# A change to a kernel

A Trainium2 kernel in raw Bass. Each change is traced through the code before it is run; then its result is given, and at the end why.

## The inputs

From the reference program:

~~~python
D_MODEL = 1024
BATCH = 1
SEQ = 256
DEPTH = 2
CTX_LEN = 256
GRID_W = 64
MLA_HEADS = 8
QK_NOPE_DIM = 64
QK_ROPE_DIM = 32
QK_HEAD_DIM = QK_NOPE_DIM + QK_ROPE_DIM
V_HEAD_DIM = 64
Q_LORA_RANK = 256
KV_LORA_RANK = 128
MLA_OUT = MLA_HEADS * V_HEAD_DIM
CONV_DIM = 512
CONV_K = 3
IN_SPLITS = [Q_LORA_RANK,
             Q_LORA_RANK + KV_LORA_RANK,
             Q_LORA_RANK + KV_LORA_RANK + QK_ROPE_DIM,
             Q_LORA_RANK + KV_LORA_RANK + QK_ROPE_DIM + CONV_DIM,
             Q_LORA_RANK + KV_LORA_RANK + QK_ROPE_DIM + 2 * CONV_DIM]
D_IN = Q_LORA_RANK + KV_LORA_RANK + QK_ROPE_DIM + 3 * CONV_DIM
KV_COL_START = Q_LORA_RANK
KV_COL_END = Q_LORA_RANK + KV_LORA_RANK + QK_ROPE_DIM
MIX_WIDTH = MLA_OUT + CONV_DIM
D_FF = 2816
N_MOD = 9
ROPE_BASE = 10000.0
EPS = 1e-6
Q_BLOCK = 128
ATTN_SCALE = 1.0 / math.sqrt(QK_HEAD_DIM)
HEAD_DIM = 64
ROPE_THETA = 10000.0
NEG_INF = -1e30
NA_HEADS = 8
NA_WIN_H = 8
NA_WIN_W = 16
DIFF_HEADS = 4
SWA_BLOCK = 128
def setup_inputs(seed=0):
    out = dict(first_inputs(seed))
    for name, value in second_inputs(seed + 1).items():
        if name != "x":
            out[name + "_2"] = value
    return out
def setup_inputs(seed=0):
    import zlib
    import numpy as np
    out = dict(_drawn_inputs(seed))
    spreads = {}
    factors = {'ctx': 3.274,
     'b_ada': 2.979,
     'q_norm_w': 8.0,
     'kv_norm_w': 8.0,
     'norm1_g_2': 5.319,
     'norm2_g_2': 4.097,
     'na_rpb_2': 8.0,
     'diff_lambda_2': 4.436,
     'diff_subln_g_2': 4.998,
     'swa_sink_2': 8.0}
    for name, (base, spread) in spreads.items():
        noise = np.random.default_rng([zlib.crc32(name.encode()), seed]).standard_normal(out[name].shape)
        drawn = base * np.exp(spread * noise) if base else spread * noise
        out[name] = __import__('jax').numpy.asarray(drawn.astype(out[name].dtype))
    for name, factor in factors.items():
        out[name] = (out[name] * factor).astype(out[name].dtype)
    return out
~~~

## The kernel

This version passes the check below. Parts that the changes do not touch are left out, as marked.

~~~python
from contextlib import ExitStack
import concourse.bass as bass
import numpy as np
from concourse import mybir
F32 = mybir.dt.float32
U32 = mybir.dt.uint32
ALU = mybir.AluOpType
ACT = mybir.ActivationFunctionType
AX = mybir.AxisListType.X
P = 128
D = 1024
KC = D // P
TL, TC = 256, 256
T = TL + TC
LAT, CTX = slice(0, TL), slice(TL, T)
EPS = 1e-6
FF = 2816
FC = FF // P
FH = FC // 2
HEADS = 8
QK, NOPE, ROPE, VD = 96, 64, 32, 64
QRANK, KVRANK = 256, 128
# ... lines 23 to 28 stand in the diff
DIFF_H = 4
SWA_Q, SWA_KV, WINDOW = 16, 4, 128
PH, NKEYS, TOPK = 8, 128, 16
HP = 2 * PH
LAM_INIT = 0.2
NEG = -1e30
LOWEST = -3.4028234663852886e38
SLOTS = 8
UNIT = 2048
BANKS = 8
WORK = 22016
def param_layout():
    sizes = dict(
        norm_w=2 * 3 * KC, b_ada=2 * MOD1 * KC, b_mod=2 * MOD2 * KC, cond1=KC * 2, cond2=KC * 2,
        q_norm=2 * 2, kv_norm=2, conv_w=2 * 3 * CC, final1=KC, norm1=2 * KC, norm2=2 * KC, final2=KC,
        lam=4 * HD, subln=1, sink=SWA_Q, bias=NA_H * 6 * GRID,
        cos1=TL, sin1=TL, cos2=TL, sin2=TL, near=GRID, band=2 * TL, ident=P, iota=P)
    at, out = 0, {}
    for name, n in sizes.items():
        out[name] = (at, n)
# ... lines 49 to 57 stand in the diff
        out += ffn(l, 2)
    peer = lambda l: [(f"peer_q_{l}", 8, UNIT), (f"peer_keys_{l}", 1, UNIT), (f"experts_{l}", P, UNIT)]
    out += [("even_in", 12, UNIT), ("even_v", 4, UNIT), ("even_out", 4, UNIT)] + peer(0)
    out += [("odd_in", 10, UNIT), ("odd_v", 1, UNIT), ("odd_out", 4, UNIT)] + peer(1)
    return out
# ... lines 63 to 66 left out
class Plan:
    def __init__(self):
        self.panel0, self.unit0, self.loads = {}, {}, []
        self.panels = self.units = 0
        sizes = {name: (n, w) for name, n, w in streams()}
        def stage(name, panels, *uses):
            self.panel0[name] = self.panels
            for stream, last in uses:
                n, w = sizes[stream]
                assert len(last) == n, (stream, n, len(last))
                self.unit0[stream] = self.units
# ... lines 78 to 93 stand in the diff
                          (f"ukv_{l}", [46]), (f"out_{l}", out4(47)))
        stage("final1", 1)
        for l, name in ((0, "even"), (1, "odd")):
            nt = (T if l == 0 else TL) // P
            stage(f"{name}_norm", 1)
# ... lines 99 to 108 left out
class Steps:
    def __init__(self, eng, sem):
        self.eng, self.sem, self.n = eng, sem, 0
    def count(self, ins):
        ins.then_inc(self.sem, 1)
        self.n += 1
    def wait(self):
        self.eng.wait_ge(self.sem, self.n)
# ... lines 117 to 119 left out
def wait_for(eng, sem, value):
    if value > 0:
        eng.wait_ge(sem, value)
def spread(ap, axis, n):
    ap = ap.unsqueeze(axis)
    return ap.to_broadcast([n if i == axis else s for i, s in enumerate(ap.shape)])
def build(nc, d, out_dram, stop=None):
    plan = Plan()
    lay, n_params = param_layout()
    with ExitStack() as ctx:
        sb = lambda name, shape: ctx.enter_context(nc.sbuf_tensor(name, shape, F32))
        sem = lambda name: ctx.enter_context(nc.semaphore(name))
        ring = sb("weight_ring", [P, SLOTS, UNIT])
        x = sb("x", [P, KC, T])
        h = sb("h", [P, KC, T])
# ... lines 135 to 142 stand in the diff
        ones = sb("ones", [P, P])
        eps = sb("eps", [P, 1])
        small = sb("small", [P, 64])
        ps = [ctx.enter_context(nc.psum_tensor(f"bank{b}", [P, 512], F32)) for b in range(BANKS)]
        gates_dram = nc.dram_tensor("gates", [P, P, T], F32, kind="Internal").ap()
        def param(name, **dims):
            at, n = lay[name]
            v = params[:, at:at + n]
            if dims:
                names = list(dims)
                v = v.rearrange(f"p ({' '.join(names)}) -> p {' '.join(names)}", **dims)
            return v
        def scratch():
            at = [0]
            def take(*shape):
                n = int(np.prod(shape))
                v = work[:, at[0]:at[0] + n]
                at[0] += n
                assert at[0] <= WORK, at[0]
                if len(shape) > 1:
                    names = "abcd"[:len(shape)]
                    v = v.rearrange(f"p ({' '.join(names)}) -> p {' '.join(names)}", **dict(zip(names, shape)))
                return v
            return take
        tile_picks = param("bias")[:, 0:3 * P].rearrange("p (a t) -> p a t", a=3)
        ident, iota = param("ident"), param("iota")
        neg_lam, lam_tmp, sub_gain = small[:, 0:1], small[:, 1:8], small[:, 8:9]
        row_max, neg_max, row_sum, row_inv = (small[:, 16 + 4 * i:20 + 4 * i] for i in range(4))
        routed = work[:, WORK - 3 * T:].rearrange("p (a t) -> p a t", a=3)
        ones_ready, lam_sums, lam_exps = sem("ones_ready"), sem("lam_sums"), sem("lam_exps")
        params_loaded, x_loaded, ctx2_loaded = sem("params_loaded"), sem("x_loaded"), sem("ctx2_loaded")
        slot_full = [sem(f"slot_full{s}") for s in range(SLOTS)]
# ... lines 175 to 181 stand in the diff
        lora_ready, conv_input, conv_ready = sem("lora_ready"), sem("conv_input"), sem("conv_ready")
        scores_done, max_ready, exp_done = sem("scores_done"), sem("max_ready"), sem("exp_done")
        probs_ready, probs_turned, turned_copied = sem("probs_ready"), sem("probs_turned"), sem("turned_copied")
        outs_done, out_copied = sem("outs_done"), sem("out_copied")
        keys_scored, picks_ready = sem("keys_scored"), sem("picks_ready")
        softmax_in, softmax_out, routed_copied = sem("softmax_in"), sem("softmax_out"), sem("routed_copied")
        first_ready, second_ready = sem("first_ready"), sem("second_ready")
        second_begun, tile_ready, gates_done, gates_copied = sem("second_begun"), sem("tile_ready"), sem("gates_done"), sem("gates_copied")
        gates_stored = [sem(f"gates_stored{b}") for b in range(2)]
        gates_loaded = [sem(f"gates_loaded{b}") for b in range(2)]
        hidden_done, gelu_ready, hidden_ready, acc_added = (
            sem("hidden_done"), sem("gelu_ready"), sem("hidden_ready"), sem("acc_added"))
        result_ready, out_stored = sem("result_ready"), sem("out_stored")
# ... lines 195 to 205 stand in the diff
            stages.append(("norm", f"norm1_{l}", dict(t=T, gain=gain1[:, l, 0], shift=m1(0))))
            stages.append(("ffn", f"ffn1_{l}", dict(t=T, n=1, l=l, gate=gate1[:, l, 0])))
            stages.append(("norm", f"norm2_{l}", dict(t=T, gain=gain1[:, l, 1], shift=m1(3))))
# ... lines 209 to 214 stand in the diff
            last = TL if l == 1 else T
            stages.append(("norm", f"{name}_norm", dict(t=T, gain=gain2[:, l, 0], shift=m2(0))))
            stages.append((name, name, dict(t=last, gate=m2(2))))
            stages.append(("norm", f"peer_norm_{l}", dict(t=last, gain=gain2[:, l, 1], shift=m2(3))))
            stages.append(("peer", f"peer_{l}", dict(t=last, l=l, gate=m2(5))))
        stages.append(("final", "final2", dict(gain=param("final2"))))
        if stop is not None:
            stages = stages[:stop]
# ... lines 223 to 229 stand in the diff
        shared_at = 4 * 520 + 2 * 4 * TL + 4 * TL
        mla_q, mla_k = take(HEADS, T), take(HEADS, T)
        mla_v = take(4, CONV)
        mla_gb = take(CC, T)
        mla_u = take(CC, T)
# ... lines 235 to 242 left out
        take = after_shared()
# ... lines 244 to 248 left out
        take = after_shared()
        sw_q, sw_k, sw_v = take(8, TL), take(2, T), take(4, 256)
        biased_odd = take(4, 520)
        take = scratch()
# ... lines 253 to 261 left out
        take = scratch()
# ... lines 263 to 265 left out
        take = scratch()
# ... lines 267 to 273 left out
        def job(q, k, nk, v, dv, row, dst, scale, prep=None, width=None, first=True, last=True, lam=False):
# ... lines 275 to 312 left out
        for kind, name, s in stages:
            if kind == "mix":
                job_lists[name] = mla_jobs(s["t"])
            elif kind == "even":
                job_lists[name] = even_jobs()
            elif kind == "odd":
                job_lists[name] = odd_jobs()
        at = {}
# ... lines 321 to 334 stand in the diff
                counts["lora"] += 2
                counts["conv"] += 1
                counts["free"] += 47
            if kind == "even":
                counts["square"] += 4
# ... lines 340 to 358 left out
        def _(sp):
            sp.dma_start(params[:], d["params"]).then_inc(params_loaded, 16)
# ... lines 361 to 363 left out
            names = [name for _, name, _ in stages]
            for name, stream, n, w, last in plan.loads:
                if name not in names:
                    break
                u0 = len(freed)
# ... lines 369 to 375 stand in the diff
                    load(u, (u0 + u) % SLOTS, d[stream][u])
                if whole > 1:
                    step = last[SLOTS] - last[0]
                    assert all(last[u + SLOTS] - last[u] == step for u in range((whole - 1) * SLOTS))
                    with sp.Fori(0, whole - 1) as i:
                        for j in range(SLOTS):
                            sp.wait_ge(panel_done, i * step + last[j])
                            load(j, (u0 + j) % SLOTS,
                                 d[stream][bass.ds(i * SLOTS + (SLOTS + j), 1)].rearrange("a p n -> p (a n)"))
                for u in range(SLOTS * whole, n):
                    sp.wait_ge(panel_done, freed[u0 + u - SLOTS])
# ... lines 387 to 389 left out
            else:
                sp.wait_ge(passed["dve"], len(stages))
            sp.dma_start(out_dram, h[:, :, LAT]).then_inc(out_stored, 16)
            sp.wait_ge(out_stored, 16)
        def barrier(eng, me, k):
            eng.drain().then_inc(passed[me], 1)
# ... lines 396 to 401 stand in the diff
            def full(u, more=0):
                pe.wait_ge(slot_full[u % SLOTS], more * 16 + 16 * (u // SLOTS + 1))
            def block_of(u, j, width=P):
                return ring[:, u % SLOTS, j * width:(j + 1) * width]
            def panel(bank, u, j0, src, cols, n=KC):
# ... lines 407 to 434 stand in the diff
                    i = mm(ps[bank][:, 0:cols], ones[:], src, start=k == 0, stop=k == len(srcs) - 1)
                i.then_inc(panel_done, 1)
            def norm_stage(name, s):
                t = s.get("t", TL)
                sum_squares(0, [h[:, kc, 0:t] for kc in range(KC)], t, at[name]["square"])
# ... lines 440 to 456 stand in the diff
                    for j in range(4):
                        pe.wait_ge(ffn_added, i * 4 + (o0 + j + 1))
                        for half in range(2):
                            u = u0 + 2 * j + half
                            full(u, i)
                            for k in range(FH):
                                kc = half * FH + k
                                o = mm(ps[j][:, 0:t], block_of(u, k), ffn_hidden[:, kc, 0:t], start=kc == 0, stop=kc == FC - 1)
                        o.then_inc(panel_done, 1)
            def out_product(name, stream, t, first):
                u0 = plan.unit0[stream]
# ... lines 468 to 472 left out
            def attention(name):
                jobs, m0, n0 = job_lists[name], at[name]["tile"], at[name]["job"]
                o0 = at[name]["out"]
                def scores(n):
                    for t in range(2):
# ... lines 478 to 480 left out
                        mm(ps[m % 4][:, 0:j["nk"]], j["q"][t], j["k"], start=True, stop=True).then_inc(scores_done, 1)
# ... lines 482 to 509 left out
            def projections(name, u0, specs, f0, p=0):
                seen = -1
                for u, j0, n, src, cols in specs:
                    pe.wait_ge(bank_free, f0 + p - 3)
# ... lines 514 to 519 left out
            def value_rows(u0, units, width, f0, p):
                pe.wait_ge(bank_free, f0 + p)
                per = UNIT // width
                for kc in range(KC):
# ... lines 524 to 526 left out
                    for tt in range(4):
                        i = mm(ps[(p + tt) % BANKS][:, 0:width], h[:, kc, tt * P:tt * P + P], block_of(u, kc % per, width),
                               start=kc == 0, stop=kc == KC - 1)
                        if kc == KC - 1:
                            i.then_inc(panel_done, 1)
                return p + 4
            def mix_stage(name, s):
                l, t, f0, q0 = s["l"], s["t"], at[name]["free"], at[name]["square"]
                u0 = plan.unit0[f"in_{l}"]
                p = projections(name, u0, [(0, 0, KC, h, t), (0, KC, KC, h, t), (1, 0, KC, h, T), (1, KC, KC, h, T),
                                           (2, 0, KC, h, T)] + [(3 + c // 2, (c % 2) * KC, KC, h, t) for c in range(CC)], f0)
                pe.wait_ge(bank_free, f0 + p - 3)
                sum_squares(p % BANKS, [mla_sq[:, c, 0:t] for c in range(2)], t, q0)
                pe.wait_ge(bank_free, f0 + p - 2)
# ... lines 541 to 547 left out
                for hd in range(HEADS):
                    pe.wait_ge(bank_free, f0 + p - 3)
                    mm(ps[p % BANKS][0:NOPE, :], ring[:, u % SLOTS, hd * NOPE:(hd + 1) * NOPE], mla_ckv,
                       start=True, stop=True).then_inc(panel_done, 1)
                    p += 1
                for tt in range(4):
                    pe.wait_ge(bank_free, f0 + p - 3)
                    mm(ps[p % BANKS][:, 0:CONV], mla_ckv[:, tt * P:tt * P + P], ring[:, u % SLOTS, CONV:2 * CONV],
                       start=True, stop=True).then_inc(panel_done, 1)
                    p += 1
                pe.wait_ge(bank_free, f0 + p + 4 - 4)
# ... lines 559 to 562 left out
            def even_stage(name, s):
                f0 = at[name]["free"]
                u0 = plan.unit0["even_in"]
# ... lines 566 to 570 left out
                pe.wait_ge(bank_free, f0 + p)
# ... lines 572 to 576 left out
            def odd_stage(name, s):
                f0 = at[name]["free"]
# ... lines 579 to 582 left out
                pe.wait_ge(bank_free, f0 + p)
# ... lines 584 to 586 left out
            def peer_stage(name, s):
                l, t, f0 = s["l"], s["t"], at[name]["free"]
                nt, t0 = t // P, at[name]["ptile"]
                projections(name, plan.unit0[f"peer_q_{l}"], [(c // 2, (c % 2) * KC, KC, h, t) for c in range(HP)], f0)
                pe.wait_ge(bank_free, f0 + 16)
                u = plan.unit0[f"peer_keys_{l}"]
                full(u)
                def key_scores(tt):
                    if tt:
                        pe.wait_ge(keys_scored, 4 * (t0 + tt))
                    for b in range(4):
# ... lines 598 to 600 left out
                        i.then_inc(panel_done, 1)
                key_scores(0)
                for tt in range(nt):
# ... lines 604 to 610 left out
                    i.then_inc(panel_done, 1)
# ... lines 612 to 624 left out
                u0 = plan.unit0[f"experts_{l}"]
# ... lines 626 to 632 left out
                def down(g, n):
                    pe.wait_ge(hidden_ready, n * GROUP + (h0 + 4 + GROUP))
                    for dc in range(KC):
                        pe.wait_ge(acc_added, n * KC + (a0 + dc + 1))
# ... lines 637 to 639 left out
                        o.then_inc(panel_done, 1)
                rounds = P // SLOTS
# ... lines 642 to 649 left out
                        up(0, i + 1, i * SLOTS + SLOTS)
                    down(1, i * 2 + 1)
                with pe.Fori(0, rounds - 1) as i:
                    one_round(i, False)
# ... lines 654 to 660 stand in the diff
                barrier(pe, "pe", i)
        @block.scalar
        def _(act):
            A = nc.scalar.activation
            def norm_stage(name, s):
# ... lines 666 to 668 left out
                for kc in range(KC):
                    A(h[:, kc, 0:t], x[:, kc, 0:t], ACT.Square).then_inc(squares_ready, 1)
                act.wait_ge(panel_done, plan.panel0[name] + 1)
                A(work[:, 0:t], ps[0][:, 0:t], ACT.Sqrt, bias=eps[:, 0:1], scale=1.0 / D).then_inc(root_ready, 1)
                if "shift" in s:
                    for kc in range(KC):
                        act.wait_ge(scaled_ready, at[name]["scaled"] + kc + 1)
                        for half in range(t // TL):
                            c = slice(half * TL, half * TL + TL)
                            A(h[:, kc, c], h[:, kc, c], ACT.Identity, bias=s["shift"][:, kc, half:half + 1],
                              scale=s["gain"][:, kc, half:half + 1])
                if name == "final1":
                    act.wait_ge(ctx2_loaded, 16)
# ... lines 682 to 694 stand in the diff
                def exps(n):
                    j = jobs[n]
                    src = biased_odd if name == "odd" else biased
                    for t in range(2):
# ... lines 699 to 718 left out
            def root(name, k, dst, panel, bank, cols, width):
                act.wait_ge(panel_done, plan.panel0[name] + panel + 1)
                A(dst, ps[bank][:, 0:cols], ACT.Sqrt, bias=eps[:, 0:1], scale=1.0 / width).then_inc(root_ready, 1)
            def mix_stage(name, s):
                t, f0 = s["t"], at[name]["free"]
                for c, (src, cols, p) in enumerate(((mla_cq[:, 0], t, 0), (mla_cq[:, 1], t, 1), (mla_ckv, T, 2))):
                    act.wait_ge(bank_free, f0 + p + 1)
                    A(mla_sq[:, c, 0:cols], src[:, 0:cols], ACT.Square).then_inc(squares_ready, 1)
# ... lines 727 to 729 left out
            def even_stage(name, s):
# ... lines 731 to 733 left out
                for hd in range(DIFF_H):
                    A(sub_sq[:, hd, :], h[:, 4 + hd, :], ACT.Square).then_inc(squares_ready, 1)
# ... lines 736 to 739 left out
            def peer_stage(name, s):
                t, t0, p0 = s["t"], at[name]["ptile"], plan.panel0[name]
                nt = t // P
                for tt in range(nt):
                    if tt:
                        act.wait_ge(picks_ready, t0 + tt)
                    for b in range(4):
                        act.wait_ge(panel_done, p0 + 16 + keys_panel(tt) + b + 1)
                        A(sc[:, 4 * b:4 * b + 4, :].rearrange("p a b -> p (a b)"), ps[b][:, :], ACT.Copy).then_inc(keys_scored, 1)
                    act.wait_ge(softmax_in, t0 + tt + 1)
                    A(soft, soft, ACT.Exp).then_inc(softmax_out, 1)
                    act.wait_ge(panel_done, p0 + 16 + picks_panel(tt, nt) + 1)
# ... lines 752 to 754 left out
                with act.Fori(0, nt) as i:
                    for half in range(2):
                        act.wait_ge(gates_stored[half], i * 16 + 16 * (t0 + 1))
# ... lines 758 to 762 left out
                        act.wait_ge(gates_copied, i * 32 + (8 + g0 + 16 * half + 16))
                        act.dma_start(gates_dram[:, :, bass.ds(i * P + half * 64, 64)].rearrange("f s t -> s f t"),
                                      gate_tile[:, half]).then_inc(gates_stored[half], 16)
                for half in range(2):
                    act.wait_ge(gates_stored[half], 16 * (t0 + nt + 1))
                h0 = at[name]["peer"] * P
                with act.Fori(0, P // 4) as i:
                    for j in range(4):
                        act.wait_ge(hidden_done, i * 4 + (h0 + j + 1))
                        act.wait_ge(hidden_ready, i * 4 + (h0 + j + 1))
                        A(gelu_out[:, j, 0:t], ps[j][:, 0:t], ACT.Gelu).then_inc(gelu_ready, 1)
            act.wait_ge(params_loaded, 16)
            for k in range(2):
                A(cond[:, k], param(f"cond{k + 1}", a=KC, b=2), ACT.Silu).then_inc(cond_ready, 1)
# ... lines 777 to 785 stand in the diff
                barrier(act, "act", i)
        @block.vector
        def _(dve):
# ... lines 789 to 815 stand in the diff
                                               spread(param(w, l=2, c=KC)[:, l], 2, 2), ALU.add, ALU.mult)
                dve.wait_ge(lam_exps, 1)
                link(V.tensor_tensor(lam_tmp[:, 4:5], lam_tmp[:, 3:4], lam_tmp[:, 2:3], ALU.subtract))
                V.tensor_scalar(neg_lam, lam_tmp[:, 4:5], -LAM_INIT, None, ALU.add)
# ... lines 820 to 822 left out
            def norm_stage(name, s):
# ... lines 824 to 827 left out
                if "shift" in s:
                    for kc in range(KC):
                        V.tensor_tensor(h[:, kc, 0:t], x[:, kc, 0:t], r, ALU.mult).then_inc(scaled_ready, 1)
                else:
                    dst = x if name == "final1" else h
                    for kc in range(KC):
                        V.scalar_tensor_tensor(dst[:, kc, 0:t], x[:, kc, 0:t], s["gain"][:, kc:kc + 1], r,
                                               ALU.mult, ALU.mult).then_inc(scaled_ready, 1)
# ... lines 836 to 838 left out
            def add_to_x(src_bank, gate, kc, t):
                for half in range(t // TL):
                    c = slice(half * TL, half * TL + TL)
                    i = V.scalar_tensor_tensor(x[:, kc, c], ps[src_bank][:, c], gate[:, kc, half:half + 1], x[:, kc, c],
                                               ALU.mult, ALU.add)
# ... lines 844 to 860 stand in the diff
                o0 = at[name]["out"]
                src = biased_odd if name == "odd" else biased
                def maxima(n):
                    j = jobs[n]
                    for t in range(2):
# ... lines 866 to 870 left out
                        if j["prep"]:
                            kind, hd = j["prep"]
                            if kind == "na":
                                add = param("bias", h=NA_H, i=6, c=GRID)[:, hd, 2 - 2 * t:6 - 2 * t, :].rearrange("p i c -> p (i c)")
                            else:
                                add = param("band", a=2, b=TL)[:, t]
# ... lines 877 to 881 left out
                        V.tensor_scalar(neg_max[:, k:k + 1], row_max[:, k:k + 1], -scale, None, ALU.mult).then_inc(max_ready, 1)
# ... lines 883 to 895 left out
                def out_copy(n):
                    j = jobs[n]
                    if j["last"]:
                        o = o0 + sum(k["last"] for k in jobs[:n])
                        dve.wait_ge(outs_done, at[name]["job"] + n + 1)
                        V.tensor_copy(j["dst"], ps[6 + o % 2][j["row"]:j["row"] + j["dv"], 0:TL]).then_inc(out_copied, 1)
# ... lines 902 to 915 left out
            def arrived(name, p):
                dve.wait_ge(panel_done, plan.panel0[name] + p + 1)
            def mix_stage(name, s):
# ... lines 919 to 921 left out
                for p, (dst, cols) in enumerate(((mla_cq[:, 0], t), (mla_cq[:, 1], t), (mla_ckv, T))):
                    arrived(name, p)
                    V.tensor_copy(dst[:, 0:cols], ps[p][:, 0:cols]).then_inc(bank_free, 1)
                arrived(name, 3)
                steps.count(V.tensor_copy(mla_kpe[pe_rows, CTX], ps[3][pe_rows, CTX]))
                V.tensor_tensor(rope_a[pe_rows, 0], ps[3][pe_rows, LAT], cos[pe_rows, :], ALU.mult).then_inc(bank_free, 1)
# ... lines 928 to 930 left out
                V.tensor_tensor(mla_kpe[pe_rows, LAT], rope_a[pe_rows, 0], rope_b[pe_rows, 0], ALU.add).then_inc(bank_free, 1)
# ... lines 932 to 948 left out
                for c in range(CC):
# ... lines 950 to 953 left out
                    V.tensor_tensor(mla_u[:, c, 0:t], mla_gc[:, 0:t], ps[(12 + 2 * c) % BANKS][:, 0:t], ALU.mult).then_inc(bank_free, 1)
# ... lines 955 to 974 left out
            def rotated_chunks(name, p, dst, chunks, ctx_too):
                for c in range(chunks):
# ... lines 977 to 980 left out
                    rope(dst[:, c, LAT], name, p, slice(0, P), param("cos2"), param("sin2")).then_inc(bank_free, 2)
                    p += 2
                return p
            def copied_panels(name, p, dsts):
                for dst in dsts:
                    arrived(name, p)
                    V.tensor_copy(dst, ps[p % BANKS][:, 0:dst.shape[1]]).then_inc(bank_free, 1)
# ... lines 988 to 1013 left out
            def peer_stage(name, s):
                l, t, t0, p0 = s["l"], s["t"], at[name]["ptile"], plan.panel0[name]
                nt = t // P
                copied_panels(name, 0, [pq[:, c, 0:t] for c in range(HP)])
                for tt in range(nt):
# ... lines 1019 to 1063 left out
                    V.tensor_tensor(picks[:, 2], soft, spread(soft_inv, 2, TOPK), ALU.mult).then_inc(picks_ready, 1)
# ... lines 1065 to 1067 left out
                with dve.Fori(0, nt) as i:
                    dve.wait_ge(second_ready, i * n_sub + (s0 + 1))
                    dve.wait_ge(first_ready, i * n_sub + (s0 + 1))
                    V.tensor_copy(tile_picks, routed[:, :, bass.ds(i * P, P)]).then_inc(tile_ready, 1)
# ... lines 1072 to 1080 left out
                for half in range(2):
                    dve.wait_ge(gates_stored[half], 16 * (t0 + nt + 1))
                link(V.memset(acc[:, :, :], 0.0))
                q0 = p0 + 16 + 5 * nt
                def hide(j, n, more):
                    g = j // GROUP
                    if j % GROUP == 0:
                        dve.wait_ge(gates_loaded[g], more * 16 + 16 * (b0 * 16 + 1))
# ... lines 1089 to 1091 left out
                def add(n):
                    dve.wait_ge(acc_added, n * KC + (a0 + 4))
                    for dc in range(KC):
                        dve.wait_ge(panel_done, n * KC + (q0 + dc + 1))
                        V.tensor_tensor(acc[:, dc, 0:t], acc[:, dc, 0:t], ps[4 + dc % 4][:, 0:t], ALU.add).then_inc(acc_added, 1)
                rounds = P // SLOTS
# ... lines 1098 to 1111 left out
                for kc in range(KC):
                    for half in range(t // TL):
                        c = slice(half * TL, half * TL + TL)
                        V.scalar_tensor_tensor(x[:, kc, c], acc[:, kc, c], s["gate"][:, kc, half:half + 1], x[:, kc, c], ALU.mult, ALU.add)
            dve.wait_ge(params_loaded, 16)
# ... lines 1117 to 1123 stand in the diff
            V.memset(gain1[:, 0, 0], 0.0).then_inc(hidden_ready, 4)
            V.memset(gain1[:, 0, 1], 0.0).then_inc(acc_added, 4)
# ... lines 1126 to 1132 stand in the diff
                barrier(dve, "dve", i)
        @block.gpsimd
        def _(pool):
            G = nc.gpsimd
            steps = Steps(pool, pool_step)
            def mix_stage(name, s):
                l, t = s["l"], s["t"]
                w = param("conv_w", l=2, k=3, c=CC)[:, l]
                pool.wait_ge(panel_done, plan.panel0[name] + 19)
# ... lines 1142 to 1158 left out
            def peer_stage(name, s):
# ... lines 1160 to 1170 left out
                for half in range(2):
                    pool.wait_ge(gates_stored[half], 16 * (t0 + nt + 1))
# ... lines 1173 to 1180 left out
            none = lambda name, s: None
# ... lines 1182 to 1200 left out
def lay_out(a):
    def pairs(w):
        k, m = w.shape
        return w.reshape(k // P, P, m // 2 // P, 2, P).transpose(2, 1, 3, 0, 4).reshape(m // 2 // P, P, -1)
    def feature(v):
        v = np.asarray(v)
        return np.moveaxis(v.reshape(*v.shape[:-1], -1, P), -1, 0).reshape(P, -1)
    def tokens(v):
        return v.reshape(TL, KC, P).transpose(2, 1, 0)
# ... lines 1210 to 1222 stand in the diff
        chunk = lambda c: conv0 + c * P + np.arange(P)
        low = n_kv - NOPE + np.arange(P)
        turned_low = low.copy()
        turned_low[NOPE:QK] = turned_columns(n_kv, ROPE // 4)
# ... lines 1227 to 1278 left out
    dc = np.arange(GRID)[None, None, :] - col[:, None, None] + GRID - 1
# ... lines 1280 to 1288 left out
    lay, n = param_layout()
    packed = np.zeros((P, n), np.float32)
    for name, (at, size) in lay.items():
# ... lines 1292 to 1305 left out
~~~

## The check

Each version is built for the chip and then run in the instruction-level simulator with its race detector on. The run must end, and the outputs must be finite and agree with the reference within bounds. A version can fail by a data race, a semaphore race, a deadlock, NaN or inf, wrong values, a read of memory that it has not written, or a refusal by the build. The simulator fills memory that was never written with NaN and refuses most reads of bytes that still belong to an earlier tile. The race detector takes semaphore waits and drains, with what follows from them, as order. Queue order serves between TensorE's matmuls and transposes, except in the row-tile case below; on another engine it does not order a compute instruction's write after an earlier compute instruction's read, whatever the distance. It also counts as data races, when nothing orders them, two engines on one PSUM bank and 32-partition quadrant, reads included; two matmuls from different row tiles of one tiling mode into one bank and quadrant; and two Pool instructions in which different Q7 cores both read or both write the same 16 partitions, the cores being counted from each operand's start partition. A wait on an engine's compute instruction covers its earlier compute instructions. Most reads of SBUF or PSUM bytes last written under another tensor's name are refused, padding included.

## Change 1, to the kernel above

~~~diff
--- before.py
+++ after.py
@@ -23,6 +23,13 @@
 CONV = 512
 CC = CONV // P
 MOD1, MOD2 = 9, 6
+TILES = 4
+COLS = 512
+PER_ROUND = TILES * COLS // P
+MODS = 2 * (MOD1 + MOD2) * KC
+ROUNDS = MODS // PER_ROUND
+EARLY = [0, 1, 2, 3, 4, 13, 14]
+BESIDE = {"ffn1_0": [5, 6], "ffn2_0": [7, 8], "ffn1_1": [9, 10], "ffn2_1": [11, 12]}
 GRID = 64
 NA_H, NA_W = 8, 16
 HD = 64
@@ -49,9 +56,8 @@
         at += n
     return out, at
 def streams():
-    ffn = lambda l, n: [(f"ffn{n}_in_{l}", FC, UNIT), (f"ffn{n}_out_{l}", 2 * KC, FH * P)]
-    out = [(f"ada_{l}", MOD1 * KC // 2, UNIT) for l in range(2)]
-    out += [(f"mod_{l}", MOD2 * KC // 2, UNIT) for l in range(2)]
+    ffn = lambda l, n: [(f"ffn{n}_in_{l}", FC + KC * len(BESIDE[f"ffn{n}_{l}"]), UNIT), (f"ffn{n}_out_{l}", 2 * KC, FH * P)]
+    out = [("mods", KC * len(EARLY), UNIT)]
     for l in range(2):
         out += ffn(l, 1)
         out += [(f"in_{l}", 9, UNIT), (f"uq_{l}", 2, UNIT), (f"ukv_{l}", 1, D), (f"out_{l}", 4, UNIT)]
@@ -78,16 +84,21 @@
                 self.loads.append((name, stream, n, w, [self.panels + p + 1 for p in last]))
                 self.units += n
             self.panels += panels
-        for l in range(2):
-            stage(f"mod1_{l}", 9, (f"ada_{l}", [u // 4 for u in range(36)]))
-        for l in range(2):
-            stage(f"mod2_{l}", 6, (f"mod_{l}", [u // 4 for u in range(24)]))
+        stage("mods", len(EARLY), ("mods", [u // KC for u in range(KC * len(EARLY))]))
+        paired = KC * len(BESIDE["ffn1_0"])
+        in_last = []
+        for f in range(FC):
+            rounds_before = min(f // KC, paired // KC)
+            in_last.append(2 * f + 1 + rounds_before)
+            if f < paired:
+                in_last.append(2 * (f + 1) + f // KC)
+        n_in = 2 * FC + paired // KC
         out4 = lambda p: [p + 2 * u + 1 for u in range(4)]
         for l in range(2):
             for n in (1, 2):
                 stage(f"norm{2 * n - 1}_{l}", 1)
-                stage(f"ffn{n}_{l}", 2 * FC + KC, (f"ffn{n}_in_{l}", [2 * f + 1 for f in range(FC)]),
-                      (f"ffn{n}_out_{l}", [2 * FC + u // 2 for u in range(2 * KC)]))
+                stage(f"ffn{n}_{l}", n_in + KC, (f"ffn{n}_in_{l}", in_last),
+                      (f"ffn{n}_out_{l}", [n_in + u // 2 for u in range(2 * KC)]))
                 if n == 1:
                     stage(f"norm2_{l}", 1)
                     stage(f"mix_{l}", 55, (f"in_{l}", [1, 3, 4, 6, 8, 12, 14, 16, 18]), (f"uq_{l}", [26, 34]),
@@ -135,8 +146,9 @@
         work = sb("work", [P, WORK])
         params = sb("params", [P, n_params])
         cond = sb("cond", [P, 2, KC, 2])
-        mod1 = sb("mod1", [P, 2, MOD1 * KC, 2])
-        mod2 = sb("mod2", [P, 2, MOD2 * KC, 2])
+        mods = sb("mods", [P, MODS, 2])
+        mod1 = mods[:, 0:2 * MOD1 * KC].rearrange("p (l v) b -> p l v b", l=2)
+        mod2 = mods[:, 2 * MOD1 * KC:].rearrange("p (l v) b -> p l v b", l=2)
         gain1 = sb("gain1", [P, 2, 3, KC, 2])
         gate1 = sb("gate1", [P, 2, 3, KC, 2])
         gain2 = sb("gain2", [P, 2, 2, KC, 2])
@@ -175,7 +187,7 @@
         panel_done = sem("panel_done")
         passed = {e: sem(f"{e}_passed") for e in ("pe", "act", "dve", "pool")}
         dve_step, pool_step = sem("dve_step"), sem("pool_step")
-        cond_ready, mod_ready = sem("cond_ready"), sem("mod_ready")
+        cond_ready, rows_copied, rows_turned, mods_ready = sem("cond_ready"), sem("rows_copied"), sem("rows_turned"), sem("mods_ready")
         squares_ready, root_ready, scaled_ready = sem("squares_ready"), sem("root_ready"), sem("scaled_ready")
         silu_ready, pair_free, ffn_added = sem("silu_ready"), sem("pair_free"), sem("ffn_added")
         bank_free = sem("bank_free")
@@ -195,11 +207,8 @@
         stages = []
         def norms():
             return len([s for s in stages if s[0] in ("norm", "final")])
-        for l in range(2):
-            stages.append(("mod", f"mod1_{l}", dict(stream=f"ada_{l}", out=mod1, l=l, n=MOD1 * KC, cond=0, bias="b_ada")))
-        for l in range(2):
-            stages.append(("mod", f"mod2_{l}", dict(stream=f"mod_{l}", out=mod2, l=l, n=MOD2 * KC, cond=1, bias="b_mod")))
-        stages.append(("gains", "gains", {}))
+        stages.append(("mods", "mods", dict(rounds=EARLY)))
+        stages.append(("gains", "gains1_0", dict(l=0)))
         for l in range(2):
             m1 = lambda v, l=l: mod1[:, l, v * KC:(v + 1) * KC, :]
             last = TL if l == 1 else T
@@ -209,6 +218,7 @@
             stages.append(("mix", f"mix_{l}", dict(t=last, l=l, gate=gate1[:, l, 1])))
             stages.append(("norm", f"norm3_{l}", dict(t=last, gain=gain1[:, l, 2], shift=m1(6))))
             stages.append(("ffn", f"ffn2_{l}", dict(t=last, n=2, l=l, gate=gate1[:, l, 2])))
+            stages.append(("gains", f"gains1_{l + 1}", dict(l=l + 1)))
         stages.append(("final", "final1", dict(gain=param("final1"))))
         for l, name in ((0, "even"), (1, "odd")):
             m2 = lambda v, l=l: mod2[:, l, v * KC:(v + 1) * KC, :]
@@ -223,7 +233,7 @@
         counts = dict(norm=0, ffn=0, free=4, square=0, root=0, lora=0, conv=0, tile=0, job=0, out=0, mod=0,
                       peer=0, ptile=0, step=0, sub16=0, scaled=0, half=0)
         take = scratch()
-        ffn_hidden, ffn_silu = take(FC, T), take(2, T)
+        ffn_hidden, ffn_silu, mod_rows = take(FC, T), take(2, T), take(len(EARLY), COLS)
         take = scratch()
         probs, turned = take(4, 520), take(2, 4, TL)
         rope_a, rope_b = take(2, TL), take(2, TL)
@@ -321,14 +331,15 @@
         for i, (kind, name, s) in enumerate(stages):
             at[name] = dict(counts)
             at[name]["stage"] = i
-            if kind == "mod":
-                counts["mod"] += 1
+            if kind == "mods":
+                counts["mod"] += len(s["rounds"])
             if kind in ("norm", "final"):
                 counts["square"] += KC
                 counts["root"] += 1
                 counts["scaled"] += KC
             if kind == "ffn":
                 counts["ffn"] += 1
+                counts["mod"] += len(BESIDE[name])
             if kind == "mix":
                 counts["square"] += 3
                 counts["root"] += 2
@@ -369,7 +380,7 @@
                 freed += last
                 def load(u, slot, src):
                     sp.dma_start(ring[:, slot, 0:w], src).then_inc(slot_full[slot], 16)
-                whole = n // SLOTS if n >= 3 * SLOTS else 1
+                whole = n // SLOTS if name == "mods" or name.startswith("peer") else 1
                 for u in range(min(SLOTS, n)):
                     if u0 + u >= SLOTS:
                         sp.wait_ge(panel_done, freed[u0 + u - SLOTS])
@@ -396,6 +407,8 @@
             for other in passed:
                 if other != me:
                     eng.wait_ge(passed[other], k + 1)
+        def gate_panel(name, f, p0):
+            return p0 + 2 * f + min(f // KC, len(BESIDE[name]))
         @block.tensor
         def _(pe):
             mm = nc.tensor.matmul
@@ -407,28 +420,34 @@
                 for kc in range(n):
                     i = mm(ps[bank][:, 0:cols], block_of(u, j0 + kc), src[:, kc, 0:cols], start=kc == 0, stop=kc == n - 1)
                 i.then_inc(panel_done, 1)
-            def mod_stage(name, s):
-                c = cond[:, s["cond"]]
-                u0, n = plan.unit0[s["stream"]], s["n"] // 2
+            def mod_unit(u, more, kc, r):
+                full(u, more)
+                for j in range(TILES):
+                    trunk = int((TILES * r + j) * (COLS // P) >= 2 * MOD1 * KC)
+                    i = mm(ps[4][32 * j:32 * j + 2, :], cond[:, trunk, kc, :], ring[:, u % SLOTS, j * COLS:(j + 1) * COLS],
+                           start=kc == 0, stop=kc == KC - 1, skip_group_check=True)
+                if kc == KC - 1:
+                    i.then_inc(panel_done, 1)
+            def turn_rows(name, rounds):
+                for k in range(len(rounds)):
+                    m = at[name]["mod"] + k
+                    pe.wait_ge(rows_copied, m + 2)
+                    wait_for(pe, mods_ready, m - 1)
+                    for c in range(COLS // P):
+                        i = nc.tensor.transpose(ps[5 + m % 2][:, c * P:(c + 1) * P], mod_rows[:, k, c * P:(c + 1) * P], ident)
+                    i.then_inc(rows_turned, 1)
+            def mods_stage(name, s):
                 pe.wait_ge(cond_ready, 2)
-                def round_of(us, more, b):
-                    for j, u in enumerate(us):
-                        full(u, more)
-                        for m in range(2):
-                            for kc in range(KC):
-                                k = 2 * j + m
-                                i = mm(ps[b][:, 2 * k:2 * k + 2], block_of(u, m * KC + kc), c[:, kc, :],
-                                       start=kc == 0, stop=kc == KC - 1)
-                    i.then_inc(panel_done, 1)
-                p0 = plan.panel0[name]
-                whole = n // SLOTS
-                with pe.Fori(0, whole) as i:
-                    for half in range(2):
-                        pe.wait_ge(mod_ready, i * 2 + (p0 + half + 1))
-                        round_of([u0 + 4 * half + j for j in range(4)], i, half)
-                for r in range(2 * whole, n // 4):
-                    pe.wait_ge(mod_ready, p0 + r + 1)
-                    round_of([u0 + 4 * r + j for j in range(4)], 0, r % 2)
+                u0 = plan.unit0["mods"]
+                def rounds(k0, n, r):
+                    with pe.Fori(0, n) as i:
+                        pe.wait_ge(rows_copied, i + (k0 + 1))
+                        for kc in range(KC):
+                            mod_unit(u0 + KC * k0 + kc, i, kc, r)
+                first = [r for r in EARLY if (TILES * r + TILES) * (COLS // P) <= 2 * MOD1 * KC]
+                rounds(0, len(first), first[0])
+                rounds(len(first), len(EARLY) - len(first), EARLY[-1])
+                turn_rows(name, s["rounds"])
             def sum_squares(bank, srcs, cols, q0):
                 for k, src in enumerate(srcs):
                     pe.wait_ge(squares_ready, q0 + k + 1)
@@ -440,17 +459,22 @@
             def ffn_stage(name, s):
                 t, f0, o0 = s["t"], at[name]["ffn"] * FC, at[name]["ffn"] * KC
                 u0 = plan.unit0[f"ffn{s['n']}_in_{s['l']}"]
-                def gate_up(j, more, f):
-                    pe.wait_ge(pair_free, f + (f0 + 1))
-                    full(u0 + j, more)
+                def gate_up(u, more, j, f):
+                    pe.wait_ge(pair_free, f + (f0 + 3))
+                    full(u, more)
                     for m in range(2):
-                        panel(2 * (j % 4) + m, u0 + j, m * KC, h, t)
-                whole = FC // SLOTS
-                with pe.Fori(0, whole) as i:
-                    for j in range(SLOTS):
-                        gate_up(j, i, i * SLOTS + j)
-                for f in range(whole * SLOTS, FC):
-                    gate_up(f, 0, f)
+                        panel(2 * (j % 2) + m, u, m * KC, h, t)
+                beside = BESIDE[name]
+                for k, r in enumerate(beside):
+                    for j in range(KC):
+                        u = u0 + 2 * (KC * k + j)
+                        gate_up(u, 0, j, KC * k + j)
+                        if j == 0:
+                            pe.wait_ge(rows_copied, at[name]["mod"] + k + 1)
+                        mod_unit(u + 1, 0, j, r)
+                for f in range(KC * len(beside), FC):
+                    gate_up(u0 + KC * len(beside) + f, 0, f, f)
+                turn_rows(name, beside)
                 pe.wait_ge(pair_free, f0 + FC + 4)
                 u0 = plan.unit0[f"ffn{s['n']}_out_{s['l']}"]
                 with pe.Fori(0, 2) as i:
@@ -654,7 +678,7 @@
                 one_round(rounds - 1, True)
             pe.wait_ge(ones_ready, 1)
             pe.wait_ge(params_loaded, 16)
-            kinds = dict(mod=mod_stage, norm=norm_stage, final=norm_stage, ffn=ffn_stage, mix=mix_stage,
+            kinds = dict(mods=mods_stage, norm=norm_stage, final=norm_stage, ffn=ffn_stage, mix=mix_stage,
                          even=even_stage, odd=odd_stage, peer=peer_stage, gains=lambda name, s: None)
             for i, (kind, name, s) in enumerate(stages):
                 kinds[kind](name, s)
@@ -682,13 +706,10 @@
             def ffn_stage(name, s):
                 t, f0, p0 = s["t"], at[name]["ffn"] * FC, plan.panel0[name]
                 def silu(j, f):
-                    act.wait_ge(panel_done, f * 2 + (p0 + 1))
+                    act.wait_ge(panel_done, gate_panel(name, f, p0) + 1)
                     act.wait_ge(pair_free, f + (f0 + 3))
-                    A(ffn_silu[:, j % 2, 0:t], ps[2 * (j % 4)][:, 0:t], ACT.Silu).then_inc(silu_ready, 1)
-                with act.Fori(0, FC // SLOTS) as i:
-                    for j in range(SLOTS):
-                        silu(j, i * SLOTS + j)
-                for f in range(FC // SLOTS * SLOTS, FC):
+                    A(ffn_silu[:, j % 2, 0:t], ps[2 * (j % 2)][:, 0:t], ACT.Silu).then_inc(silu_ready, 1)
+                for f in range(FC):
                     silu(f, f)
             def attention(name):
                 jobs, m0, n0 = job_lists[name], at[name]["tile"], at[name]["job"]
@@ -777,9 +798,11 @@
             act.wait_ge(x_loaded, 32)
             none = lambda name, s: None
             def gains_stage(name, s):
+                if s["l"] < 2:
+                    return
                 act.wait_ge(lam_sums, 1)
                 A(lam_tmp[:, 2:4], lam_tmp[:, 0:2], ACT.Exp).then_inc(lam_exps, 1)
-            kinds = dict(mod=none, gains=gains_stage, norm=norm_stage, final=norm_stage, ffn=ffn_stage, mix=mix_stage,
+            kinds = dict(mods=none, gains=gains_stage, norm=norm_stage, final=norm_stage, ffn=ffn_stage, mix=mix_stage,
                          even=even_stage, odd=lambda name, s: attention(name), peer=peer_stage)
             for i, (kind, name, s) in enumerate(stages):
                 kinds[kind](name, s)
@@ -789,27 +812,40 @@
             V = nc.vector
             steps = Steps(dve, dve_step)
             link = steps.link
-            def mod_stage(name, s):
-                bias = param(s["bias"], l=2, n=s["n"])[:, s["l"]]
+            bias_all = params[:, lay["b_ada"][0]:lay["b_ada"][0] + MODS]
+            def take_rounds(name, rounds):
+                for k, r in enumerate(rounds):
+                    m = at[name]["mod"] + k
+                    dve.wait_ge(rows_turned, m + 1)
+                    chunks = slice(PER_ROUND * r, PER_ROUND * r + PER_ROUND)
+                    tiles = lambda ap: ap.rearrange("p (j c) b -> p j c b", j=TILES)
+                    V.tensor_tensor(tiles(mods[:, chunks, :]),
+                                    ps[5 + m % 2][:, :].rearrange("p (c j r) -> p j c r", j=TILES, r=32)[:, :, :, 0:2],
+                                    tiles(spread(bias_all[:, chunks], 2, 2)), ALU.add).then_inc(mods_ready, 1)
+            def mods_stage(name, s):
                 p0 = plan.panel0[name]
-                for r in range(s["n"] // 8):
-                    dve.wait_ge(panel_done, p0 + r + 1)
-                    V.tensor_tensor(s["out"][:, s["l"], 8 * r:8 * r + 8, :], ps[r % 2][:, 0:16].rearrange("p (a b) -> p a b", b=2),
-                                    spread(bias[:, 8 * r:8 * r + 8], 2, 2), ALU.add).then_inc(mod_ready, 1)
+                with dve.Fori(0, len(EARLY)) as i:
+                    dve.wait_ge(panel_done, i + (p0 + 1))
+                    V.tensor_scalar(mod_rows[:, bass.ds(i, 1), :].rearrange("p a n -> p (a n)"), ps[4][:, :], 1.0, None, ALU.mult)\
+                        .then_inc(rows_copied, 1)
+                take_rounds(name, s["rounds"])
             def gains_stage(name, s):
+                l = s["l"]
+                dve.wait_ge(mods_ready, at[name]["mod"])
+                if l < 2:
+                    m = mod1[:, l].rearrange("p (v c) b -> p v c b", c=KC)
+                    w = param("norm_w", l=2, n=3, c=KC)[:, l]
+                    for n in range(3):
+                        V.scalar_tensor_tensor(gain1[:, l, n], m[:, 3 * n + 1], 1.0, spread(w[:, n], 2, 2), ALU.add, ALU.mult)
+                        V.tensor_scalar(gate1[:, l, n], m[:, 3 * n + 2], 1.0 if n == 1 else 0.5, None, ALU.mult)
+                    return
                 lam = param("lam", a=4, b=HD)
                 for k in range(2):
                     steps.count(V.tensor_tensor(work[:, k * HD:(k + 1) * HD], lam[:, 2 * k], lam[:, 2 * k + 1], ALU.mult))
                 steps.wait()
                 V.tensor_reduce(lam_tmp[:, 0:2], work[:, 0:2 * HD].rearrange("p (a b) -> p a b", a=2), AX, ALU.add)\
                     .then_inc(lam_sums, 1)
-                dve.wait_ge(mod_ready, 2 + 30)
                 for l in range(2):
-                    m = mod1[:, l].rearrange("p (v c) b -> p v c b", c=KC)
-                    w = param("norm_w", l=2, n=3, c=KC)[:, l]
-                    for n in range(3):
-                        V.scalar_tensor_tensor(gain1[:, l, n], m[:, 3 * n + 1], 1.0, spread(w[:, n], 2, 2), ALU.add, ALU.mult)
-                        V.tensor_scalar(gate1[:, l, n], m[:, 3 * n + 2], 1.0 if n == 1 else 0.5, None, ALU.mult)
                     m = mod2[:, l].rearrange("p (v c) b -> p v c b", c=KC)
                     for n, w in enumerate(("norm1", "norm2")):
                         V.scalar_tensor_tensor(gain2[:, l, n], m[:, 3 * n + 1], 1.0,
@@ -844,17 +880,19 @@
                 return i
             def ffn_stage(name, s):
                 t, f0, p0 = s["t"], at[name]["ffn"] * FC, plan.panel0[name]
-                def gated(j, f, dst):
-                    dve.wait_ge(silu_ready, f + (f0 + 1))
-                    dve.wait_ge(panel_done, f * 2 + (p0 + 2))
-                    V.tensor_tensor(dst, ffn_silu[:, j % 2, 0:t], ps[2 * (j % 4) + 1][:, 0:t], ALU.mult).then_inc(pair_free, 1)
-                with dve.Fori(0, FC // SLOTS) as i:
-                    for j in range(SLOTS):
-                        gated(j, i * SLOTS + j, ffn_hidden[:, bass.ds(i * SLOTS + j, 1), 0:t].rearrange("p a t -> p (a t)"))
-                for f in range(FC // SLOTS * SLOTS, FC):
-                    gated(f, f, ffn_hidden[:, f, 0:t])
+                beside = BESIDE[name]
+                for f in range(FC):
+                    dve.wait_ge(silu_ready, f0 + f + 1)
+                    dve.wait_ge(panel_done, gate_panel(name, f, p0) + 2)
+                    V.tensor_tensor(ffn_hidden[:, f, 0:t], ffn_silu[:, f % 2, 0:t], ps[2 * (f % 2) + 1][:, 0:t], ALU.mult)\
+                        .then_inc(pair_free, 1)
+                    k = (f + 1) // KC - 1
+                    if (f + 1) % KC == 0 and k < len(beside):
+                        dve.wait_ge(panel_done, gate_panel(name, f, p0) + 3)
+                        V.tensor_copy(mod_rows[:, k, :], ps[4][:, :]).then_inc(rows_copied, 1)
+                take_rounds(name, beside)
                 for dc in range(KC):
-                    dve.wait_ge(panel_done, p0 + 2 * FC + dc + 1)
+                    dve.wait_ge(panel_done, p0 + 2 * FC + len(beside) + dc + 1)
                     add_to_x(dc % 4, s["gate"], dc, t).then_inc(ffn_added, 1)
             def attention(name):
                 jobs, m0 = job_lists[name], at[name]["tile"]
@@ -1117,7 +1155,7 @@
             V.memset(eps[:, :], EPS).then_inc(pair_free, 4)
             V.memset(small[:, :], 0.0).then_inc(ffn_added, 4)
             V.memset(gain2[:, 0, 0], 0.0).then_inc(bank_free, 4)
-            V.memset(gain2[:, 0, 1], 0.0).then_inc(mod_ready, 2)
+            V.memset(ps[4][:, :], 0.0).then_inc(rows_copied, 1)
             V.memset(gain2[:, 1, 0], 0.0).then_inc(gates_copied, 8)
             V.memset(gain2[:, 1, 1], 0.0).then_inc(gates_stored[0], 16)
             V.memset(gain1[:, 1, 0], 0.0).then_inc(gates_stored[1], 16)
@@ -1126,7 +1164,7 @@
             V.memset(gain1[:, 0, 2], 0.0).then_inc(gates_done, 4)
             V.memset(gain1[:, 1, 1], 0.0).then_inc(first_ready, 1)
             V.memset(gain1[:, 1, 2], 0.0).then_inc(second_ready, 1)
-            kinds = dict(mod=mod_stage, gains=gains_stage, norm=norm_stage, final=norm_stage, ffn=ffn_stage, mix=mix_stage,
+            kinds = dict(mods=mods_stage, gains=gains_stage, norm=norm_stage, final=norm_stage, ffn=ffn_stage, mix=mix_stage,
                          even=even_stage, odd=odd_stage, peer=peer_stage)
             for i, (kind, name, s) in enumerate(stages):
                 kinds[kind](name, s)
@@ -1210,13 +1248,20 @@
     def row_blocks(w, units):
         k, m = w.shape
         return w.reshape(units, k // P // units, P, m).transpose(0, 2, 1, 3).reshape(units, P, -1)
-    d = {}
+    groups = [w[l].reshape(KC, P, -1, COLS)[:, :, g] for w in (a["w_ada"], a["w_mod_2"]) for l in range(2)
+              for g in range(w.shape[2] // COLS)]
+    def mod_round(r):
+        return np.stack(groups[TILES * r:TILES * r + TILES], axis=2).reshape(KC, P, UNIT)
+    d = {"mods": np.concatenate([mod_round(r) for r in EARLY])}
     n_kv = QRANK + KVRANK
     for l in range(2):
-        d[f"ada_{l}"], d[f"mod_{l}"] = pairs(a["w_ada"][l]), pairs(a["w_mod_2"][l])
         for n in (1, 2):
             w = a[f"w_ffn{n}_in"][l].reshape(KC, P, 2, FC, P).transpose(3, 1, 2, 0, 4)
-            d[f"ffn{n}_in_{l}"] = w.reshape(FC, P, UNIT)
+            w = w.reshape(FC, P, UNIT)
+            beside = np.concatenate([mod_round(r) for r in BESIDE[f"ffn{n}_{l}"]])
+            n_beside = len(beside)
+            pair = np.stack([w[:n_beside], beside], axis=1).reshape(2 * n_beside, P, UNIT)
+            d[f"ffn{n}_in_{l}"] = np.concatenate([pair, w[n_beside:]])
             w = a[f"w_ffn{n}_out"][l].reshape(2, FH, P, KC, P).transpose(3, 0, 2, 1, 4)
             d[f"ffn{n}_out_{l}"] = w.reshape(2 * KC, P, FH * P)
         conv0 = n_kv + ROPE
~~~

### Trace

1. Hunks in order.
- Constants: MODS=240, ROUNDS=15, PER_ROUND=16, EARLY (7 rounds), BESIDE (2 per ffn).
- `streams`: a `mods` stream of 56 units; each ffn_in grows from 22 to 38.
- `Plan`: new stage counts, `in_last`, `n_in`=46.
- Buffers: one `mods` tile, with `mod1` and `mod2` as views.
- Semaphores: `mod_ready` becomes `rows_copied`, `rows_turned` and `mods_ready`.
- Stages: one `mods`, then gains1_0, gains1_1, gains1_2.
- Work: `mod_rows` of 7x512. `counts["mod"]` now counts rounds.
- SP: the rule for `whole`.
- PE: `mod_unit` on ps[4], `turn_rows` on ps[5] and ps[6], gate pairs in banks 0..3.
- ACT and DVE: ffn loops unrolled, new waits, row copies, `take_rounds`.
- DVE start: memset of ps[4].
- Host: `mods` and paired ffn_in arrays.

2. Do the rounds cover what the gains read? mod1 has 144 chunks, so rounds 0..8. Layer 0 needs chunks 0..71, held by rounds 0..4, which are early. gains1_0 waits `mods_ready` >= 7. Rounds 5..8 fall in the ffns of layer 0, and gains1_1 waits 11. Rounds 9..14 are the rest, and gains1_2 waits 15. `trunk` switches at 4r+j=36, which is round 9, so the two Foris with r=0 and r=14 choose the right cond. b_ada and b_mod are adjacent in `sizes`, so `bias_all` spans both.

3. PE `mod_unit`: M=2, output at partitions 32j, K=128. These are four column tiles of one row tile. The PSUM page gives `first_mm` a region of bank x written quadrant, so the start at kc=0 for each j leaves the other quadrants alone. Partitions outside the two rows hold the memset or later finite data under the same bank name. PE waits `rows_copied` >= 1 first, so the memset is ordered before it.

4. `rows_copied` starts at 1. Round m waits m+1: m=0 waits 1, and m=7 (first ffn, k=0) waits 8, which is 1 plus 7 copies. `turn_rows` waits m+2, meaning that round m is copied. Bank 5+m%2 is reused after m-2, and `mods_ready` >= m-1 says m-2 was added. No wait points forward in either queue.

5. Transposed layout: partition 32j+b lands at column c*128+32j+b, and the pattern "(c j r)" with r 0:2 reads exactly this. Chunk j*4+c matches "(j c)" on `mods`. Host groups put l first, then 18 groups per layer for w_ada and 12 for w_mod. The operands are one PSUM, one SBUF and an SBUF output, each with three free dims, which is legal for VectorE.

6. ffn panels. gate_panel: f=0 gives 0, f=7 gives 14, f=8 gives 17, f=21 gives 44. After f=7 the round panel is index 16, and DVE waits 14+3=17. After f=15: 31+3=34, for index 33. `in_last` for a mods unit: f=0 gives index 2 (gate of f=1), f=7 gives 16, f=15 gives 33. MATMULs complete in order, so each release covers the unit's readers. n_in=44+2, and DVE's out wait uses 2*FC+2. The counts agree.

7. Pair banks now repeat every two f. PE waits `pair_free` >= f0+f+3. With the initial 4, that means gated f-2 is done, and gated f-2 itself followed its silu. Closed. `pair_free` ends at f0+FC+4, as the out wait asks.

8. Work: 11264+1024+3584=15872 of 22016. `mod_rows` overlaps other stages' scratch only across barriers. In gains1_2 the lam products use work[0:128] after a barrier. `lam_sums` and `lam_exps` still have one increment each, and ACT returns early for l<2, so they pair up.

9. SP, the new `whole = n // SLOTS if name == "mods" or name.startswith("peer") else 1`. For mods: n=56, whole=7, step=1, so the Fori makes 6 trips and the tail range(56,56) is empty. ffn_in: whole=1, tail 8..37 unrolled with `freed`. even_in (12) and odd_in (10) stay at 1. Does every peer stream suit the rule? `name` in `plan.loads` is the stage name, since `names` is tested against it, and peer_stage reads `plan.panel0[name]` with name peer_l for all its streams. peer_q has n=8, whole=1, empty tail. experts has n=128, whole=16, tail empty. peer_keys has n=1, so whole = 1//8 = 0.

10. Follow peer_keys_0. The first loop, range(min(8,1)), loads unit 0 into slot u0%8, adding 16 to that `slot_full`. `whole > 1` is false. Then `for u in range(SLOTS * whole, n)` is range(0,1), not empty: the wait is on `freed[u0 + 0 - SLOTS]`, the very value already met, and the following line, left out, can hardly be other than the load that this wait guards. The old rule gave 1 for n<24, hence range(8,1), empty.

11. So the key unit is loaded twice into one slot with nothing between the two DMAs. The DMA page says that two DMAs are not ordered by sharing a queue, so the two writes to the same SBUF bytes race. PE's `full(u)` passes after 16 of the combined increments, so its reads of the keys may also meet the second write. The semaphore is shared by both transfers, and the slot stays 16 ahead: the next expert unit there is waited for at a count that its predecessor already supplied. The values in both copies are equal, so numbers alone would not expose the keys, but the early expert wait can.

12. Ranking: everything up to the odd and even stages closes. The first fault is in peer_0, certain on every schedule given the tail load: two unordered writes to one ring slot, with a semaphore ambiguity on `slot_full` beside it. The memory access comes before its increment, so a data race is the forecast, a semaphore race second. The one unseen line is the tail load.

Verdict before the run: it fails with a data race (chance of passing: 7 in 100).

### Result

The version failed with a data race.

~~~text
RaceCondition: Single-core race (core 0)
WRITE(weight_ring) without proper synchronization with prior op WRITE(weight_ring) that updates slot_full4 to 672, but this WRITE only waited on slot_full4 >= 656. Both are SDMA packets (numbered per (queue, engine) ring, over the whole run, in the order their producers registered them): prior is packets on HWDGE queue of SP (qSPDynamicHW) engines 0,1,2,3,4,5,6,7,8,9,10,11,12,13,14,15 (#335 on engine 0); current is packets on HWDGE queue of SP (qSPDynamicHW) engines 0,1,2,3,4,5,6,7,8,9,10,11,12,13,14,15 (#336 on engine 0): same ring (engine 0), but no packet from #335 up to (not including) #33 [cut]
Prior Instruction I-691 :  SP DMACopy wait:S[panel_done]>=388 out=[dt.float32@weight_ring_set+8192:[[16384, 128], [1, 2048]]] in=[dt.float32@in_peer_keys_0_set:[[2048, 128], [1, 2048]]] queue=qSPDynamicHW mode=Copy oob_is_err=True cce_op=AluOpType.bypass single_packet=False ant_dge_precooked=True  update:S[slot_full4]+=16
Current Instruction I-693 :  SP DMACopy wait:S[panel_done]>=388 out=[dt.float32@weight_ring_set+8192:[[16384, 128], [1, 2048]]] in=[dt.float32@in_peer_keys_0_set:[[2048, 128], [1, 2048]]] queue=qSPDynamicHW mode=Copy oob_is_err=True cce_op=AluOpType.bypass single_packet=False ant_dge_precooked=True  update:S[slot_full4]+=16
~~~

## Trying a fix

Steps 9 to 11 found it. I-691 and I-693 both load `peer_keys_0`, unit 332, into slot 4 (offset 8192 = 4 * 2048); the 42nd load there should reach 672. The repair must restore the floor of 1 for `whole`, so that the tail is empty when n = 1.

~~~diff
--- before.py
+++ after.py
@@ -381,5 +381,5 @@
                 def load(u, slot, src):
                     sp.dma_start(ring[:, slot, 0:w], src).then_inc(slot_full[slot], 16)
-                whole = n // SLOTS if name == "mods" or name.startswith("peer") else 1
+                whole = max(1, n // SLOTS) if name == "mods" or name.startswith("peer") else 1
                 for u in range(min(SLOTS, n)):
                     if u0 + u >= SLOTS:
~~~

With `whole` 1, the tail of `peer_keys_0` and `peer_keys_1` is range(8, 1), so each is loaded once and `slot_full4` stays in step with `full(u)`. The values for mods (7), peer_q (1) and experts (16) do not change, and no space or semaphore is added. What remains is a fault hidden behind this one: the rest of peer_0, the odd stages, or wrong values from the new rows of modulations. Earlier counts were recounted and close, so the odds are good. Chance of passing: 90 in 100.

The patched version passed the check.

The run confirms the cause: with `max(1, n // SLOTS)` the check passes, both key streams included. The patched version was not run on a chip. The patch cures the fault by removing the duplicate load, not by ordering it, and gives up neither an overlap nor a part of the change. The same line serves `peer_keys_1`, and no other printed place needs mending. The values of the modulations came out within bounds too.

## Why change 1 failed

The rule that decides the case is that the head loop, the Fori and the tail of a stream must together load each unit once. The head loads min(`SLOTS`, n) units whatever `whole` is, so the tail, which starts at `SLOTS * whole`, needs a `whole` of at least 1. The old size test, `if n >= 3 * SLOTS else 1`, kept `whole` at 1 or more. The new test goes by the stage name, which covers every stream of the stage, the keys included.

A chip is exposed too (not run). The Trainium skill's page "DMA: Bandwidth & Descriptors" says that two DMAs through the same engine are not ordered. Equal data hides the double write itself, but the slot's `slot_full` stays 16 ahead: expert unit 340 is waited for at 688, which the extra load already supplies, so TensorE may read the slot before its weights land.

The trace in hindsight. Steps 9 and 10 decided it, and both hold. Step 10 rested on the left-out load after the tail wait; I-693, with the same wait and target as I-691, confirms it. The semaphore running 16 ahead, found in step 11, goes with the extra load, so the patched version lacks it. The modulation rounds, panel counts and bank reuse of steps 2 to 8 stand unchanged in the patched version, which passed and differs only in the `whole` line.

To carry over. When a loop-splitting rule is rekeyed from a size test to a name, evaluate it for every stream that the name covers, the shortest included, and check that the head, Fori and tail ranges together load each unit exactly once.
